# A change to a kernel

A Trainium2 kernel in raw Bass. Each change is traced through the code before it is run; then its result is given, and at the end why.

## The inputs

From the reference program:

~~~python
D_MODEL = 1024
BATCH = 1
SEQ = 512
DEPTH = 1
HEAD_DIM = 64
FOX_HEADS = 8
NSA_HEADS = 8
NSA_KV_HEADS = 2
CMP_BLOCK = 32
CMP_STRIDE = 16
CMP_HIDDEN = 256
SLC_BLOCK = 64
SLC_TOPK = 16
WINDOW = 512
Q_BLOCK = 128
N_GROUPS = 4
EXPERTS_PER_GROUP = 4
N_EXPERTS = N_GROUPS * EXPERTS_PER_GROUP
TOP_K_IN_GROUP = 2
D_EXPERT = 512
RMS_EPS = 1e-6
NEG_INF = -1e30
FORCE_SCORE = 1e4
FOX_W = FOX_HEADS * HEAD_DIM
NSA_W = NSA_HEADS * HEAD_DIM
NSA_KV_W = NSA_KV_HEADS * HEAD_DIM
IN_COLS = (FOX_W, FOX_W, FOX_W, FOX_HEADS,
           NSA_W, NSA_KV_W, NSA_KV_W, NSA_KV_W, NSA_KV_W, NSA_KV_W, NSA_KV_W, 3 * NSA_HEADS,
           D_MODEL, D_MODEL)
D_IN = sum(IN_COLS)
GRID_W = 64
EPS = 1e-6
NEG_INF_2 = -1e30
NA_HEADS = 8
NA_HEAD_DIM = 64
NA_WIN_H = 8
NA_WIN_W = 16
NA_QBLOCK_W = 16
NA_BAND_W = NA_QBLOCK_W + NA_WIN_W
NA_WIDTH = NA_HEADS * NA_HEAD_DIM
MLA_HEADS = 8
MLA_QK_NOPE = 64
MLA_QK_ROPE = 32
MLA_V_DIM = 64
MLA_Q_LORA = 256
MLA_KV_LORA = 128
MLA_QBLOCK = 128
def setup_inputs(seed=0):
    out = dict(first_inputs(seed))
    for name, value in second_inputs(seed + 1).items():
        if name != "x":
            out[name + "_2"] = value
    return out
def setup_inputs(seed=0):
    import zlib
    import numpy as np
    out = dict(_drawn_inputs(seed))
    spreads = {}
    factors = {'fox_q_g': 8.0,
     'fox_k_g': 4.316,
     'nsa_q_g': 8.0,
     'nsa_k_g': 7.517,
     'cmp_k_pos': 2.889,
     'b_group': 2.86,
     'b_router': 8.0,
     'mla_q_norm_g_2': 2.893,
     'ffn2_post_g_2': 3.368}
    for name, (base, spread) in spreads.items():
        noise = np.random.default_rng([zlib.crc32(name.encode()), seed]).standard_normal(out[name].shape)
        drawn = base * np.exp(spread * noise) if base else spread * noise
        out[name] = __import__('jax').numpy.asarray(drawn.astype(out[name].dtype))
    for name, factor in factors.items():
        out[name] = (out[name] * factor).astype(out[name].dtype)
    return out
~~~

## The kernel

This version passes the check below. Parts that the changes do not touch are left out, as marked.

~~~python
import numpy as np
P = 128
T, D = 512, 1024
NT = T // P
KD = D // P
H, DH = 8, 64
NE, NG, EPG, FE = 16, 4, 4, 512
NSLOT_BLOCKS = (2 * T + NE * (P - 1)) // P
F = 2816
NF = F // P
NCMP = 31
NEG = -1e30
RING = 3
SLOT = 4096
LAG = 3
CONSTS = {}
# ... lines 17 to 23 left out
def shape_constants():
# ... lines 25 to 47 left out
    for c0, band in ((0, 0), (16, 8), (48, 32)):
        col = c0 + np.arange(16)
# ... lines 50 to 56 left out
def weight_blocks(w):
    def chunks(m, c0, c1, cols):
        return m[c0 * P:c1 * P, cols].rearrange("(c p) n -> p c n", p=P)
    blocks = {}
    w_in, w_in2 = w["w_in"][0], w["w_in_2"][0]
    first = []
    for lo in (0, 512, 1024, 1544, 2056):
# ... lines 64 to 67 left out
    for lo in (2848, 3360):
        first.append([(0, 512, chunks(w_in, 0, 8, slice(lo, lo + 512)))])
    first.append([(0, 1024, chunks(w["w_fox_up"][0], 0, 4, slice(0, 1024)))])
    for lo in (3872, 4384):
        first.append([(0, 512, chunks(w_in, 0, 8, slice(lo, lo + 512)))])
    first.append([(0, 1024, chunks(w["w_nsa_up"][0], 0, 4, slice(0, 1024)))])
    for lo in (0, 512):
# ... lines 75 to 77 left out
    for lo, hi in ((0, 512), (512, 1024), (1024, 1536), (1536, 1952)):
        mid.append([(0, hi - lo, chunks(w_in2, 0, 8, slice(lo, hi)))])
    mid.append([(0, 768, chunks(w["mla_w_uq_2"][0], 0, 2, slice(0, 768))),
                (1536, 1024, chunks(w["mla_w_ukv_2"][0], 0, 1, slice(0, 1024)))])
# ... lines 82 to 101 stand in the diff
        return nc.alloc_sbuf_tensor(name, shape, dt)
# ... lines 103 to 111 stand in the diff
    rstd = sb("rstd", [P, 32])
    small = sb("small", [P, 1000])
    isml = sb("isml", [P, 64], i32)
    sums = sb("sums", [P, 8])
    nmax = sb("nmax", [P, 8])
    rr = sb("rr", [P, 8])
# ... lines 118 to 124 stand in the diff
        ap = arena[:, at:at + n]
        if len(shape) == 2:
            ap = ap.rearrange("p (a b) -> p a b", a=shape[0])
        if len(shape) == 3:
            ap = ap.rearrange("p (a b c) -> p a b c", a=shape[0], b=shape[1])
        return ap
    def c_(name):
        at, width = CONSTS[name]
# ... lines 133 to 147 left out
    PT = hn[:, :, :].rearrange("p (u a) b -> p u (a b)", u=2).rearrange("p u (j q) -> p u j q", j=4)
# ... lines 149 to 160 left out
    pos_raw = hn[0:32, 0, 0:P]
    gate_sig = carve(0, NT, D)
    mixtmp = carve(4096, 2, 512)
    Xb, XT = carve(0, D), carve(1024, KD, P)
    sg, hb, HTs, Yb = carve(2048, 512), carve(2560, 512), carve(3072, 4, P), carve(3584, D)
# ... lines 166 to 173 stand in the diff
    z3 = carve(13312, NT, 416)
    PB2 = carve(14976, 4, T)
    tab2 = carve(17024, 2, 768)
    sq_na = carve(18560, 4, T)
    rpbs = carve(20608, 64)
# ... lines 179 to 184 left out
    ps = [psum[:, i, :] for i in range(8)]
    Xs = nc.dram_tensor("x_slots", (24 * P, D), f32, kind="Internal").ap()
    Ys = nc.dram_tensor("y_slots", (NSLOT_BLOCKS * P, D), f32, kind="Internal").ap()
    Rp = nc.dram_tensor("rpb_padded", (H * 15, 64), f32, kind="Internal").ap()
    names = """x_in const_in moe_load0 moe_load1 moe_load2 y_stored load0 load1 load2 load3 gain_in0 gain_in1 gain_used head_gain_in pos_in misc_in cn_gain_in
        route_in hn_ready ht_psum ht_ready var_ready root_ready dve_step act_step pool_step
        sumsq z_psum z_evac sq_done sq_used head_ready tr_psum tr_evac k2_ready pos_psum pos_evac cmp_psum
        pos_bias_ready gelu_done cmp2_psum kcn_ready kcn_psum kct_ready
        fox_u fox_l lf_ready gate_raw gates_ready cum_psum cum_ready
# ... lines 194 to 200 stand in the diff
    loaded = [s[f"load{i}"] for i in range(RING)]
    blocks = weight_blocks(w)
    def place(n):
        return n % RING, n // RING
    def released(n, i=0):
        if n < 6:
            return s["z_psum"], 4 * n + 4
        if n < 8:
# ... lines 209 to 221 stand in the diff
        return (s["mla_psum"], 16) if k == 4 else (s["o2_psum"], 8 * (k - 4))
    def arrived(pe, n, i=0):
        slot, use = place(n)
        pe.wait_ge(loaded[slot], 32 * (use + 1) + 32 * i)
# ... lines 226 to 231 stand in the diff
    def half(ap, h):
        return ap[64 * (h % 2):64 * (h % 2) + 64]
    def make_phase(name):
        units, steps, groups, pairs = [], [], [], []
        if name == "first":
# ... lines 237 to 239 left out
        for g, (kind, h) in enumerate(heads):
            groups.append(dict(kind=kind, h=h, first=len(steps)))
            branches = {"fox": ("fox",), "nsa": ("slc", "win", "cmp"), "na": ("na",), "mla": ("mla",)}[kind]
            for br in branches:
                u = len(units)
                unit = dict(pair=g // 2, pv=[], last_of_pair=(br == branches[-1] and h % 2 == 1))
# ... lines 246 to 248 left out
                if kind in ("fox", "nsa") and br != "cmp":
# ... lines 250 to 255 left out
                    for i in range(NT):
                        n = P * (i + 1)
                        steps.append(dict(
# ... lines 259 to 262 left out
                            blocks=[(P * j, P) for j in range(i + 1)], rows=P, dst=P * i))
                    for j in range(NT):
                        unit["pv"].append((v_of(j), (j, P * j, T), (P * j, T), first_br and j == 0, last_br and j == NT - 1))
                elif br == "cmp":
                    for i in range(NT):
                        steps.append(dict(
                            u=u, g=g, lhsT=half(nqT, h)[:, h // 2, P * i:P * i + P], rhs=half(kcT, h)[:, kv, :],
                            keys=NCMP, mask=False, tab=None, const_tab=None, shift=512 + NCMP * i, first=i == 0,
                            last=i == NT - 1, gate=gates[:, 24 * i + 3 * h:24 * i + 3 * h + 1],
                            blocks=[(0, NCMP)], rows=NCMP, dst=P * i))
                    unit["pv"].append((vcmp[:, 64 * kv:64 * kv + 64], (0, 0, T), (0, T), False, True))
                elif kind == "na":
                    q_of = half(qT2, h)[:, h // 2, :]
                    k_of = half(kT2, h)[:, h // 2, :].rearrange("p (r c) -> p r c", r=8)
                    for b in range(4):
                        band = (0, 8, 24, 32)[b]
                        steps.append(dict(
                            u=u, g=g, lhsT=q_of[:, P * b:P * b + P], rhs=k_of[:, :, band:band + 32], keys=256,
                            mask=False, tab=None, const_tab=None, shift=256 * (0, 1, 1, 2)[b], first=b == 0,
                            last=b == 3, gate=None, blocks=[(0, P), (P, P)], rows=P, dst=P * b))
# ... lines 283 to 293 left out
        for unit in units:
            unit["h"] = 0
        at = 0
# ... lines 297 to 305 left out
        ph.update(n0=n_steps, u0=n_units, p0=n_pairs)
# ... lines 307 to 356 left out
    def attend_dve(dve, ph, evac, tables=None):
# ... lines 358 to 366 left out
        for m in range(len(steps) + LAG + 1):
            if m < len(steps):
# ... lines 369 to 379 left out
                nc.vector.tensor_tensor_reduce(
                    out=ph["pb"][:, (n0 + m) % 4, 0:n], in0=ps[(n0 + m) % 3][:, 0:n], in1=bias_of(ph, st), scale=-1.0,
                    scalar=3e38, op0=ALU.add, op1=ALU.min, accum_out=nmax[:, k:k + 1]).then_inc(s["scored"], 1)
# ... lines 383 to 387 left out
    def attend_act(act, ph, evac=None, tables=None):
# ... lines 389 to 391 left out
        for m in range(len(steps) + LAG + 1):
# ... lines 393 to 403 left out
            if 0 <= m - LAG < len(steps):
# ... lines 405 to 410 left out
                nj, rows = len(st["blocks"]), st["rows"]
                src = ps[3 + (n0 + n) % 2][0:rows, 0:P * nj].rearrange("p (j q) -> p j q", j=nj)
# ... lines 413 to 432 left out
    first, na, mla = phases
    def free_tab(eng, ph, g):
        if g >= 2:
            eng.wait_ge(s["scored"], ph["n0"] + ph["groups"][g - 1]["first"])
    def counter():
        return [0]
    def last_block(eng):
        return eng.value_load(isml[0:1, 32:33], min_val=2 * T // P - 1, max_val=NSLOT_BLOCKS - 1)
    block = nc.Block()
    with block, nc.allow_non_contiguous_dma(reason="gains of heads and outputs, a column each"):
        @block.sync
        def _(sp):
            def load(n, pieces, wait=None, sem_of=loaded):
                slot = place(n)[0]
                landed = sem_of[slot] if sem_of is loaded else moe_loaded[(n - AT_MOE) % RING]
                if n >= RING:
                    sem, value = wait or released(n - RING)
                    sp.wait_ge(sem, value)
                if len(pieces) == 1:
                    at, width, src = pieces[0]
                    k = src.shape[1] // 2
                    pieces = [(at, width, src[:, 0:k, :]), (at + k * width, width, src[:, k:, :])]
                for at, width, src in pieces:
                    k, cols = src.shape[1], src.shape[2]
                    if width == 288 and cols == 8:
                        dst = ring[:, slot, 0:k * width].rearrange("p (c n) -> p c n", c=k)[:, :, at:at + cols]
# ... lines 459 to 468 stand in the diff
            for n, pieces in enumerate(blocks["first"]):
                load(n, pieces)
            def expert(b):
                return sp.value_load(isml[0:1, ds(8 + b, 1)] if not isinstance(b, int) else isml[0:1, 8 + b:9 + b],
                                     min_val=0, max_val=NE - 1)
            def expert_weights(k, name, e, wait):
                load(AT_MOE + k, [(0, 512 if name != "w_down" else 1024,
                                   w[name][0][ds(e, 1), :, :].rearrange("o (c p) f -> p (o c) f", p=P))],
                     wait=wait, sem_of=moe_loaded)
            sp.wait_ge(s["routed"], 1)
            last = last_block(sp)
# ... lines 480 to 485 left out
            expert_weights(4, "w_down", e0, (s["gu_psum"], 2))
            with sp.Fori(2, last + 1) as b:
                e = expert(b)
                expert_weights(5, "w_gate", e, (s["gu_psum"], 2 * b - 1))
                expert_weights(6, "w_up", e, (s["gu_psum"], 2 * b))
# ... lines 491 to 511 stand in the diff
            sp.wait_ge(s["out_dma"], 16 * NT)
        @block.gpsimd
        def _(pool):
# ... lines 515 to 548 left out
            for g, last in enumerate((4, 8, 16, 24)):
                pool.wait_ge(s["z_evac"], last)
# ... lines 551 to 578 left out
            for k in range(2):
                for t in range(NT):
                    pool.indirect_dma_start(Xs[:, :], bass.IndirectOffsetOnAxis(ap=isml[:, 4 * k + t:4 * k + t + 1], axis=0),
                                            hn[:, t, :], None).then_inc(s["scattered"], 16)
# ... lines 583 to 586 left out
            last = last_block(pool)
            with pool.Fori(1, last + 1) as b:
                pool.wait_ge(s["xtr_psum"], 2 * b + 2)
                pool.dma_start(Xb, Xs[ds(P * b + P, P), :]).then_inc(s["x_slot"], 16)
                pool.wait_ge(s["yb_ready"], b)
                pool.dma_start(Ys[ds(P * b - P, P), :], Yb).then_inc(s["y_out"], 16)
            pool.wait_ge(s["yb_ready"], last + 1)
            pool.dma_start(Ys[ds(P * last, P), :], Yb).then_inc(s["y_out"], 16)
            pool.wait_ge(s["y_stored"], 1)
            for t in range(NT):
                for k in range(2):
                    n = 2 * t + k
                    if n >= 4:
                        pool.wait_ge(s["res_ready" if k else "y_used"], (4 if k else 0) + t - 1)
                    pool.indirect_dma_start(Yg[:, n % 4, :], None, Ys[:, :], bass.IndirectOffsetOnAxis(
# ... lines 602 to 608 stand in the diff
            pool.wait_ge(s["rpb_in"], 16)
            pool.dma_start(Rp, rpbs[0:120, :]).then_inc(s["rpb_out"], 16)
            pool.wait_ge(s["rpb_out"], 16)
            for h in range(H):
                for r in range(8):
                    src = bass.AP(tensor=Rp.tensor, offset=Rp.offset + 64 * (15 * h + r), ap=[[1, 16], [64, 8], [1, 48]])
# ... lines 615 to 628 left out
        def _(pe):
# ... lines 630 to 642 left out
            pe.wait_ge(s["ht_ready"], 8)
            def project(n, sem, cols, job):
                arrived(pe, n)
                wv = slot_view(n, 8, cols)
# ... lines 647 to 717 left out
            pe.wait_ge(s["pt_ready"], len(first["steps"]))
# ... lines 719 to 736 left out
            pe.wait_ge(s["ht_ready"], 16)
# ... lines 738 to 744 left out
            pe.wait_ge(s["ht_ready"], 24)
# ... lines 746 to 765 left out
            def gate_up(k, i=0):
                for g in range(2):
                    moe_arrived(pe, k + g, i)
                    wv = slot_view(AT_MOE + k + g, 8, 512)
                    for c in range(KD):
                        mm = nc.tensor.matmul(ps[g], XT[:, c, :], wv[:, c, :], start=c == 0, stop=c == KD - 1)
                    mm.then_inc(s["gu_psum"], 1)
# ... lines 773 to 777 left out
            def down(k, i=0):
                moe_arrived(pe, k, i)
                wv = slot_view(AT_MOE + k, 4, 1024)
                for hf in range(2):
                    for c in range(4):
                        mm = nc.tensor.matmul(ps[4 + hf], HTs[:, c, :], wv[:, c, 512 * hf:512 * hf + 512], start=c == 0, stop=c == 3)
                    mm.then_inc(s["y_psum"], 1)
# ... lines 785 to 790 left out
            def gate_up_and_down(b):
# ... lines 792 to 795 left out
                if not (isinstance(b, int) and b == 1):
                    pe.wait_ge(s["yb_ready"], b - 1)
# ... lines 798 to 800 left out
            last = last_block(pe)
            with pe.Fori(2, last + 1) as b:
                gate_up_and_down(b)
            pe.wait_ge(s["hts_ready"], last + 1)
            pe.wait_ge(s["yb_ready"], last)
# ... lines 806 to 848 stand in the diff
                n = AT_MID + q // 4
                if q % 4 == 0:
                    arrived(pe, n)
                cols = 512 if q < 12 else 416
                wv = slot_view(n, 8, cols)
# ... lines 854 to 874 left out
            def norm_sums(k, sq_):
# ... lines 876 to 880 left out
                mm.then_inc(s["nrm_psum"], 1)
# ... lines 882 to 908 left out
            for j in range(16):
                src, h = (qz, j) if j < 8 else (kf, j - 8)
# ... lines 911 to 922 left out
            for hf in range(2):
                arrived(pe, AT_MID + 5 + hf)
                wv = slot_view(AT_MID + 5 + hf, 8, 512)
                for t in range(NT):
                    for k in range(2):
# ... lines 928 to 942 stand in the diff
            def chained(ins):
                steps_done[0] += 1
# ... lines 945 to 950 left out
            def norm_squares(k):
                for t in range(NT):
                    if k == 0:
                        act.wait_ge(s["x_in"], 16 * NT)
                    else:
                        act.wait_ge(s["res_ready"], 4 * (k - 1) + t + 1)
# ... lines 957 to 971 stand in the diff
            act.wait_ge(s["pos_evac"], 1)
            norm_squares(0)
            to_hT(0)
            def z_copy(blk, dst, cols):
                for t in range(NT):
                    j = 4 * blk + t
                    act.wait_ge(s["z_psum"], j + 1)
                    nc.scalar.activation(dst[:, t, :], ps[j % 4][:, 0:cols], ACT.Copy).then_inc(s["z_evac"], 1)
# ... lines 980 to 1003 left out
            def fox_table(g):
# ... lines 1005 to 1008 left out
                nc.scalar.activation(tab[:, g % 2, 0:T], ps[7], ACT.Copy).then_inc(s["fox_tab"], 1)
            attend_act(act, first, tables=fox_table)
            for stage in range(2):
                for q in range(8):
                    hf, t = divmod(q, 4)
# ... lines 1014 to 1023 left out
            def slot_copy(b):
                for h_ in range(2):
                    act.wait_ge(s["xtr_psum"], 2 * b + (h_ + 1))
                    nc.scalar.activation(XT[:, 4 * h_:4 * h_ + 4, :], ps[2 + h_].rearrange("p (c q) -> p c q", c=4),
                                         ACT.Copy).then_inc(s["xt_ready"], 1)
            def expert_block(b):
                act.wait_ge(s["gu_psum"], 2 * b + 1)
                if not (isinstance(b, int) and b == 0):
                    act.wait_ge(s["hb_ready"], b)
                nc.scalar.activation(sg, ps[0], ACT.Silu).then_inc(s["silu_done"], 1)
                slot_copy(b + 1)
                act.wait_ge(s["htr_psum"], b + 1)
                nc.scalar.activation(HTs, ps[6].rearrange("p (c q) -> p c q", c=4), ACT.Copy).then_inc(s["hts_ready"], 1)
# ... lines 1037 to 1063 stand in the diff
                act.wait_ge(s["z2_psum"], q + 1)
                r = q % 4
                dst = (qT2, kT2, v2, z3)[q // 4][:, r, :]
                src = ps[q % 8][:, 0:dst.shape[1]]
                if q < 4:
                    dst = dst.rearrange("p (b r c) -> p r b c", b=4, r=8)
                    src = src.rearrange("p (r b c) -> p r b c", r=8, b=4)
                nc.scalar.activation(dst, src, ACT.Copy, scale=0.125 if q < 4 else 1.0)\
                    .then_inc(s["z2_evac"], 1)
            def squares(ph, dst):
                def evac(u):
                    unit = ph["units"][u]
# ... lines 1076 to 1086 left out
            for c in range(3):
                act.wait_ge(s["cn_psum"], c + 1)
                nc.scalar.activation(cT[:, c, :], ps[c], ACT.Copy).then_inc(s["ct_ready"], 1)
            for t in range(NT):
                for q in range(4):
# ... lines 1092 to 1095 left out
                    else:
# ... lines 1097 to 1100 left out
                        nc.scalar.activation(vm[:, t, :].rearrange("p (h n) -> p h n", h=H)[:, h:h + 4, :],
                                             kv[:, :, 64:128], ACT.Copy).then_inc(s["mla_evac"], 1)
            for j in range(0, 16, 2):
                act.wait_ge(s["mt_psum"], j + 1)
                dst = qTm if j < 8 else kTm
# ... lines 1106 to 1115 stand in the diff
            V = nc.vector
            def chained(ins):
# ... lines 1118 to 1142 left out
            def post_norm(factor):
                row_rstd()
                k = gains_used[0]
                dve.wait_ge(s[f"gain_in{k % 2}"], 16 * (k // 2 + 1))
                for t in range(NT):
                    chained(V.scalar_tensor_tensor(out=hn[:, t, :], in0=hn[:, t, :], scalar=rstd[:, t:t + 1],
                                                   in1=gain[:, k % 2, :], op0=ALU.mult, op1=ALU.mult))
                    V.scalar_tensor_tensor(out=xres[:, t, :], in0=hn[:, t, :], scalar=factor, in1=xres[:, t, :],
                                           op0=ALU.mult, op1=ALU.add).then_inc(s["res_ready"], 1)
                gains_used[0] += 1
                V.memset(nmax[:, 0:1], 0.0).then_inc(s["gain_used"], 1)
# ... lines 1154 to 1158 left out
            def head_norm(g):
                n = 32 if g < 3 else 16
                src = sq if g < 3 else sq[:, :, 0:256]
# ... lines 1162 to 1303 left out
            V.tensor_tensor(rt[:, 0:64], M[0], M[1], ALU.add).then_inc(s["chosen"], 1)
            gd = rt[:, 1024:1040].rearrange("p (t n) -> p t n", t=R)
            chained(V.tensor_tensor(gd, logits[:, :, 0:4], bc(top_g, 4), ALU.subtract))
            V.tensor_tensor(rt[:, 1040:1044], top2, top1, ALU.subtract).then_inc(s["exp_in"], 1)
# ... lines 1308 to 1344 left out
            def hidden(b):
                dve.wait_ge(s["silu_done"], b + 1)
                dve.wait_ge(s["gu_psum"], 2 * b + 2)
                V.tensor_tensor(hb, ps[1], sg, ALU.mult).then_inc(s["hb_ready"], 1)
            def y_copy(b):
                dve.wait_ge(s["y_psum"], 2 * b + 2)
                if not (isinstance(b, int) and b == 0):
                    dve.wait_ge(s["y_out"], 16 * b)
                V.tensor_copy(Yb, psum[:, 4:6, :].rearrange("p a b -> p (a b)")).then_inc(s["yb_ready"], 1)
# ... lines 1354 to 1356 left out
            last = last_block(dve)
# ... lines 1358 to 1361 left out
            dve.wait_ge(s["y_out"], 16 * last + 16)
            V.tensor_copy(Yb[0:1, 0:1], psum[0:1, 4, 0:1]).then_inc(s["y_stored"], 1)
            for t in range(NT):
                for k in range(2):
                    n = 2 * t + k
                    dve.wait_ge(s[f"y_back{n % 4}"], 16 * (n // 4 + 1))
                    if k:
                        dve.wait_ge(s["y_used"], t + 1)
# ... lines 1370 to 1389 stand in the diff
            zsq = carve(20672, 256)
            for t in range(NT):
                for k, (a, b_) in enumerate(((0, 256), (256, 384))):
                    ins = V.tensor_tensor_reduce(out=zsq[:, 0:b_ - a], in0=z3[:, t, a:b_], in1=z3[:, t, a:b_], scale=1.0,
                                                 scalar=0.0, op0=ALU.mult, op1=ALU.add, accum_out=ss[:, 16 + 4 * k + t:17 + 4 * k + t])
# ... lines 1395 to 1403 left out
            def na_table(g):
# ... lines 1405 to 1408 left out
                src = ps[7][:, 0:384].rearrange("p (j u) -> p j u", j=8)
# ... lines 1410 to 1415 left out
            dve.wait_ge(s["nrm_psum"], 1)
# ... lines 1417 to 1446 left out
            for j in range(1, 16, 2):
                dve.wait_ge(s["mt_psum"], j + 1)
                dst = qTm if j < 8 else kTm
                V.tensor_copy(dst[0:96, j % 8, :], ps[j % 3][0:96]).then_inc(s["mt_dve"], 1)
            dve.wait_ge(s["mla_tab"], 1)
            attend_dve(dve, mla, copy_out(mla, hT[:, 4:8, :], 988))
            dve.wait_ge(s["nrm_psum"], 2)
            variance(rstd[:, 28:32], ps[7][:, 4:8], 512).then_inc(s["var_ready"], 1)
            inverse_root(rstd[:, 28:32])
            for q in range(8):
                hf, t = divmod(q, 4)
                f_ = hn[:, t, 512 * hf:512 * hf + 512]
                dve.wait_ge(s["o2_psum"], 2 * q + 1)
                chained(V.tensor_scalar(f_, ps[(2 * q) % 6], rstd[:, 24 + t:25 + t], None, ALU.mult))
                dve.wait_ge(s["o2_psum"], 2 * q + 2)
# ... lines 1462 to 1470 stand in the diff
        "ffn1_post_g_2", "mix_pre_g_2", "w_in_2", "na_rpb_2", "mla_q_norm_g_2", "mla_w_uq_2", "mla_kv_norm_g_2",
        "mla_w_ukv_2", "na_out_norm_g_2", "mla_out_norm_g_2", "w_out_2", "mix_post_g_2", "ffn2_pre_g_2",
# ... lines 1473 to 1490 left out
~~~

## The check

Each version is built for the chip and then run in the instruction-level simulator with its race detector on. The run must end, and the outputs must be finite and agree with the reference within bounds. A version can fail by a data race, a semaphore race, a deadlock, NaN or inf, wrong values, a read of memory that it has not written, or a refusal by the build. The simulator fills memory that was never written with NaN and refuses most reads of bytes that still belong to an earlier tile.

## Change 1, to the kernel above

~~~diff
--- before.py
+++ after.py
@@ -82,20 +82,16 @@
     for lo in (0, 512):
         mid.append([(0, 512, chunks(w["w_out_2"][0], 0, 8, slice(lo, lo + 512)))])
     blocks["mid"] = mid
-    for n in ("1", "2"):
-        blocks["down" + n] = [[(0, 512, chunks(w[f"ffn{n}_w_down_2"][0], c0, c1, slice(half, half + 512)))]
-                              for half in (0, 512) for c0, c1 in DOWN_SPLIT]
     return blocks
-DOWN_SPLIT = ((0, 8), (8, 16), (16, NF))
-N_FIRST, N_MID, N_GU, N_DOWN = 16, 7, NF // 2, 6
-AT_MOE = N_FIRST
-AT_FFN1 = AT_MOE
-AT_MID = AT_FFN1 + N_GU + N_DOWN
-AT_FFN2 = AT_MID + N_MID
+N_FIRST = 16
+AT_MOE = AT_MID = N_FIRST
+HALF = NF // 2
+UNITS = HALF + (HALF + 1) // 2
+RAW = 4
 def build_blocks(nc, w, out):
     import concourse.bass as bass
     from concourse import mybir
-    f32, i32 = mybir.dt.float32, mybir.dt.int32
+    f32, i32, f32r = mybir.dt.float32, mybir.dt.int32, mybir.dt.float32r
     ALU, ACT, AX = mybir.AluOpType, mybir.ActivationFunctionType, mybir.AxisListType
     ds = bass.ds
     def sb(name, shape, dt=f32):
@@ -103,9 +99,7 @@
     def view(ap, dims, off=0):
         return bass.AP(tensor=ap.tensor, offset=ap.offset + off, ap=[ap.ap[0]] + dims)
     const = sb("const", [P, NCONST])
-    ring = sb("ring", [P, RING, SLOT])
     xres = sb("xres", [P, NT, D])
-    hT = sb("hT", [P, KD, T])
     hn = sb("hn", [P, NT, D])
     gain = sb("gain", [P, 2, D])
     ss = sb("ss", [P, 32])
@@ -118,7 +112,14 @@
     cmp_w2 = sb("cmp_w2", [P, 2, 2, DH])
     w_route = sb("w_route", [P, KD, 20])
     AR = 21880
-    arena = sb("arena", [P, AR])
+    slab_at = (nc.sbuf_base + 31) // 32 * 32
+    slab = sb("slab", [P, RING * SLOT + KD * T + AR])
+    ring = slab[:, 0:RING * SLOT].rearrange("p (s n) -> p s n", s=RING)
+    hT = slab[:, RING * SLOT:RING * SLOT + KD * T].rearrange("p (k t) -> p k t", k=KD)
+    ARENA = RING * SLOT + KD * T
+    arena = slab[:, ARENA:]
+    def parts(name, at, *shape):
+        return nc.alloc_sbuf_tensor_at(name, [P] + list(shape), f32r, offset=slab_at + 4 * at)
     def carve(at, *shape):
         n = int(np.prod(shape))
         assert at + n <= AR, (at, shape)
@@ -166,8 +167,11 @@
     Yg = carve(4608, 4, D)
     rt = carve(8704, 2048)
     zeros = cmp_w2[:, :, :, :].rearrange("p a b c -> p (a b c)")
-    hid = carve(0, NF, T)
-    sgb = carve(NF * T, 2, T)
+    w_hi, w_lo = parts("w_hi", 0, 2, 2048), parts("w_lo", SLOT, 2, 2048)
+    hT_hi, hT_lo = parts("hT_hi", 2 * SLOT, KD, T), parts("hT_lo", 3 * SLOT, KD, T)
+    hid_hi, hid_lo = parts("hid_hi", ARENA, HALF, T), parts("hid_lo", ARENA + HALF * T, HALF, T)
+    sgb = carve(2 * HALF * T, 2, T)
+    raw = carve(AR - RAW * 2048, RAW, 2048)
     qT2, kT2, Vband = carve(0, 4, T), carve(2048, 4, T), carve(4096, 4, 1024)
     v2 = carve(8192, NT, 512)
     xrev = carve(10240, H, 384)
@@ -194,7 +198,7 @@
         tab_psum fox_tab nsa_tab na_tab mla_tab score_psum scored expd recd scaled pt_psum pt_ready pv_psum o_evac o_sq
         mix_psum mix_sig mixed res_ready route_psum chosen exp_in exp_out routed zero_ready zero_out scattered x_slot xtr_psum xt_ready
         gu_psum silu_done hb_ready htr_psum hts_ready y_psum yb_ready y_out y_back0 y_back1 y_back2 y_back3 y_used
-        ff_psum ff_silu ff_hid fd_block fd_psum f_evac
+        raw0 raw1 raw2 raw3 split_hi split_lo unit_done ff_silu gated hid_high ff_hid fd_psum f_evac hT_low_ready
         z2_psum z2_evac rpb_in rpb_pad rpb_out rpb_zero xrev_in band_in cn_ready cn_psum ct_ready
         mla_psum mla_evac roped mt_psum mt_act mt_dve nrm_psum o2_psum out_dma vm_free""".split()
     s = {n: nc.alloc_semaphore(n) for n in names}
@@ -209,13 +213,6 @@
             return s["cmp_psum"], 2 * (n - 5)
         if n < N_FIRST:
             return s["mix_psum"], (4, 8, 16, 20, 24, 32, 36, 40)[n - 8]
-        for f, at in ((0, AT_FFN1), (1, AT_FFN2)):
-            k = n - at
-            if 0 <= k < N_GU:
-                return s["ff_psum"], NF * f + 2 * k + 2
-            if N_GU <= k < N_GU + N_DOWN:
-                half, part = divmod(k - N_GU, 3)
-                return (s["fd_block"], 4 * f + 2 * half + part + 1) if part < 2 else (s["fd_psum"], 8 * f + 4 * half + 4)
         k = n - AT_MID
         if k < 4:
             return s["z2_psum"], 4 * k + 4
@@ -226,6 +223,29 @@
     moe_loaded = [s[f"moe_load{i}"] for i in range(RING)]
     def moe_arrived(pe, k, i=0):
         pe.wait_ge(moe_loaded[k % RING], 32 * (k // RING + 1) + 32 * i)
+    raw_in = [s[f"raw{i}"] for i in range(RAW)]
+    def unit_used(eng, g, v, i=0):
+        if v == UNITS - 1:
+            eng.wait_ge(s["fd_psum"], 8 * g + 8)
+        else:
+            eng.wait_ge(s["unit_done"], i + ((UNITS - 1) * g + v + 1))
+    def split_high(g, v, i=0):
+        act, u = nc.scalar, UNITS * g + v
+        act.wait_ge(raw_in[u % RAW], 32 * (u // RAW + 1) + (i * 8))
+        if v >= 2:
+            unit_used(act, g, v - 2, i)
+        elif g % 2:
+            unit_used(act, g - 1, UNITS + v - 2)
+        act.activation(w_hi[:, u % 2, :], raw[:, u % RAW, :], ACT.Copy).then_inc(s["split_hi"], 1)
+    def split_low(g, v, i=0):
+        dve, u = nc.vector, UNITS * g + v
+        dve.wait_ge(s["split_hi"], i + (u + 1))
+        dve.tensor_tensor(w_lo[:, u % 2, :], raw[:, u % RAW, :], w_hi[:, u % 2, :].bitcast(f32), ALU.subtract)\
+            .then_inc(s["split_lo"], 1)
+    def products(out, high, low, by_high, by_low, first, last):
+        nc.tensor.matmul(out, high, by_high, start=first, stop=False)
+        nc.tensor.matmul(out, high, by_low, start=False, stop=False)
+        return nc.tensor.matmul(out, low, by_high, start=False, stop=last)
     def slot_view(n, chunks, width, at=0):
         slot = place(n)[0]
         return ring[:, slot, at:at + chunks * width].rearrange("p (c n) -> p c n", c=chunks)
@@ -459,10 +479,6 @@
                     else:
                         dst = ring[:, slot, at:at + k * width].rearrange("p (c n) -> p c n", c=k)[:, :, 0:cols]
                     sp.dma_start(dst, src).then_inc(landed, 16)
-            def load_gu(n, name, b, wait=None):
-                gu = w[name][0]
-                load(n, [(2048 * g, 256, gu[:, ds(b * 256 + g * F, 256)].rearrange("(c p) n -> p c n", p=P))
-                         for g in range(2)], wait=wait)
             for t in range(NT):
                 sp.dma_start(xres[:, t, :], w["x"][0, t * P:(t + 1) * P, :]).then_inc(s["x_in"], 16)
             sp.dma_start(const[:, :], w["consts"]).then_inc(s["const_in"], 16)
@@ -491,21 +507,34 @@
                 before = expert(b - 1)
                 expert_weights(7, "w_down", before, (s["y_psum"], 2 * b - 2))
             expert_weights(5, "w_down", expert(last), (s["gu_psum"], 2 * last + 1))
-            def ffn(f, at, name):
-                for b in range(3):
-                    load_gu(at + b, name + "_w_gu_2", b,
-                            ((s["gu_psum"], 2 * last + 2), (s["y_psum"], 2 * last), (s["y_psum"], 2 * last + 2))[b] if f == 0 else None)
+            def ffn_half(g, name):
+                gu, down, first_chunk = w[name + "_w_gu_2"][0], w[name + "_w_down_2"][0], HALF * (g % 2)
+                def unit(v, sources, i=0):
+                    u = UNITS * g + v
+                    if v >= 3 or g:
+                        sp.wait_ge(s["split_lo"], i + max(1, u + 1 - RAW))
+                    for at, src in sources:
+                        k, cols = src.shape[1], src.shape[2]
+                        sp.dma_start(raw[:, u % RAW, at:at + k * cols].rearrange("p (c n) -> p c n", c=k), src)\
+                            .then_inc(raw_in[u % RAW], 16)
+                def gate_up_unit(v, i=0):
+                    unit(v, [(1024 * k, gu[:, ds(i * P + ((first_chunk + v) * P + k * F), P)].rearrange("(c p) n -> p c n", p=P))
+                             for k in range(2)], i)
+                for v in range(3):
+                    gate_up_unit(v)
                 with sp.Fori(0, 2) as i:
-                    for q in range(3):
-                        load_gu(at + 3 + q, name + "_w_gu_2", 3 * i + (3 + q), (s["ff_psum"], 6 * i + (NF * f + 2 * q + 2)))
-                for b in (9, 10):
-                    load_gu(at + b, name + "_w_gu_2", b)
-                for k, pieces in enumerate(blocks["down" + name[-1]]):
-                    load(at + N_GU + k, pieces)
-            ffn(0, AT_FFN1, "ffn1")
+                    for q in range(4):
+                        gate_up_unit(3 + q, 4 * i)
+                for j in range(0, HALF, 2):
+                    rows = down[(first_chunk + j) * P:(first_chunk + min(j + 2, HALF)) * P, :].rearrange("(c p) n -> p c n", p=P)
+                    unit(HALF + j // 2, [(512 * rows.shape[1] * k, rows[:, :, 512 * k:512 * k + 512]) for k in range(2)])
+            ffn_half(0, "ffn1")
+            ffn_half(1, "ffn1")
             for k, pieces in enumerate(blocks["mid"]):
-                load(AT_MID + k, pieces)
-            ffn(1, AT_FFN2, "ffn2")
+                load(AT_MID + k, pieces, wait=(s["fd_psum"], 16) if k < RING else None)
+            sp.wait_ge(s["nrm_psum"], 2)
+            ffn_half(2, "ffn2")
+            ffn_half(3, "ffn2")
             for t in range(NT):
                 sp.wait_ge(s["res_ready"], 4 * 4 + t + 1)
                 sp.dma_start(out[0, t * P:(t + 1) * P, :], xres[:, t, :]).then_inc(s["out_dma"], 16)
@@ -602,7 +631,7 @@
                         ap=isml[:, 4 * k + t:4 * k + t + 1], axis=0)).then_inc(s[f"y_back{n % 4}"], 16)
             for k in range(2, 5):
                 load_gain(k)
-            pool.wait_ge(s["fd_psum"], 8)
+            pool.wait_ge(s["fd_psum"], 16)
             nc.gpsimd.memset(rpbs[0:120, :], 0.0).then_inc(s["rpb_zero"], 1)
             pool.wait_ge(s["rpb_zero"], 1)
             pool.dma_start(rpbs[0:120, 16:47], w["na_rpb_2"][0].rearrange("h a b -> (h a) b")).then_inc(s["rpb_in"], 16)
@@ -806,43 +835,56 @@
             down(2, last)
             pe.wait_ge(s["yb_ready"], last + 1)
             pe.wait_ge(s["xt_ready"], 2 * last + 4)
-            def ffn(f, at):
-                def chunk_pair(n, j, k, i=0):
-                    arrived(pe, n, i)
-                    wv = ring[:, place(n)[0], :].rearrange("p (g c n) -> p g c n", g=2, c=8)
-                    for q in range(2):
-                        if k + q >= 3:
-                            pe.wait_ge(s["ff_hid"], j + (NF * f + q - 2))
-                        for g in range(2):
-                            for c in range(KD):
-                                mm = nc.tensor.matmul(ps[2 * ((k + q) % 3) + g], wv[:, g, c, P * q:P * q + P], hT[:, c, :],
-                                                      start=c == 0, stop=c == KD - 1)
-                        mm.then_inc(s["ff_psum"], 1)
-                chunk_pair(at, 0, 0)
-                chunk_pair(at + 1, 2, 2)
-                with pe.Fori(0, 3) as i:
-                    for q in range(3):
-                        chunk_pair(at + 2 + q, 6 * i + (4 + 2 * q), 4 + 2 * q, i)
-                for hf in range(2):
-                    for part, (c0, c1) in enumerate(DOWN_SPLIT):
-                        n = at + N_GU + 3 * hf + part
-                        arrived(pe, n)
-                        if part == 0 and hf == 0:
-                            pe.wait_ge(s["ff_hid"], NF * f + NF)
-                        wv = slot_view(n, c1 - c0, 512)
-                        for t in range(NT):
-                            for c in range(c0, c1):
-                                mm = nc.tensor.matmul(ps[4 * hf + t], hid[:, c, P * t:P * t + P], wv[:, c - c0, :],
-                                                      start=c == 0, stop=c == NF - 1)
-                            if part == 2:
-                                mm.then_inc(s["fd_psum"], 1)
-                            elif t == NT - 1:
-                                mm.then_inc(s["fd_block"], 1)
-                if f == 0:
-                    pe.wait_ge(s["f_evac"], 8)
+            def ffn_half(g):
+                base = HALF * g
+                evac = 24 * (g // 2) + 8 * (g % 2)
+                def gate_up_unit(v, i=0):
+                    u = UNITS * g + v
+                    pe.wait_ge(s["split_lo"], i + (u + 1))
+                    if v >= 2:
+                        pe.wait_ge(s["ff_hid"], i + (base + v - 1))
+                    elif g % 2:
+                        pe.wait_ge(s["f_evac"], evac - 8 + 2 * v + 2)
+                    for k in range(2):
+                        for c in range(KD):
+                            col = 1024 * k + P * c
+                            mm = products(ps[2 * (v % 2) + k], w_hi[:, u % 2, col:col + P], w_lo[:, u % 2, col:col + P],
+                                          hT_hi[:, c, :], hT_lo[:, c, :], c == 0, c == KD - 1)
+                    mm.then_inc(s["unit_done"], 1)
+                for v in range(3):
+                    gate_up_unit(v)
+                with pe.Fori(0, 2) as i:
+                    for q in range(4):
+                        gate_up_unit(3 + q, 4 * i)
+                for j in range(0, HALF, 2):
+                    v = HALF + j // 2
+                    u = UNITS * g + v
+                    n = min(2, HALF - j)
+                    pe.wait_ge(s["split_lo"], u + 1)
+                    if j == 0 and g % 2:
+                        pe.wait_ge(s["f_evac"], evac)
+                    if j > 0:
+                        pe.wait_ge(s["ff_hid"], base + HALF)
+                    else:
+                        pe.wait_ge(s["ff_hid"], base + HALF - 1)
+                    for m in (4, 5, 6, 7, 0, 1, 2, 3) if j == 0 else range(8):
+                        t, hf = divmod(m, 2)
+                        if j == 0 and m == 0:
+                            pe.wait_ge(s["ff_hid"], base + HALF)
+                        for c in range(j, j + n):
+                            col = 512 * (n * hf + c - j)
+                            mm = products(ps[m], hid_hi[:, c, P * t:P * t + P], hid_lo[:, c, P * t:P * t + P],
+                                          w_hi[:, u % 2, col:col + 512], w_lo[:, u % 2, col:col + 512],
+                                          c == 0, c == HALF - 1)
+                        if j + n == HALF:
+                            mm.then_inc(s["fd_psum"], 1)
+                    if j + n < HALF:
+                        mm.then_inc(s["unit_done"], 1)
             to_features(3)
-            pe.wait_ge(s["ht_ready"], 32)
-            ffn(0, AT_FFN1)
+            pe.wait_ge(s["hT_low_ready"], 8)
+            ffn_half(0)
+            ffn_half(1)
+            pe.wait_ge(s["f_evac"], 16)
             to_features(4)
             pe.wait_ge(s["ht_ready"], 40)
             for q in range(16):
@@ -928,15 +970,16 @@
                         j = 8 * hf + 2 * t + k
                         bank = j % 6
                         if j >= 6:
-                            pe.wait_ge(s["f_evac"], 8 + (j - 6) // 2 + 1)
+                            pe.wait_ge(s["f_evac"], 16 + (j - 6) // 2 + 1)
                         for c in range(4):
                             mm = nc.tensor.matmul(ps[bank], hT[:, 4 * k + c, P * t:P * t + P], wv[:, 4 * k + c, :],
                                                   start=c == 0, stop=c == 3)
                         mm.then_inc(s["o2_psum"], 1)
-            pe.wait_ge(s["f_evac"], 16)
+            pe.wait_ge(s["f_evac"], 24)
             to_features(5)
-            pe.wait_ge(s["ht_ready"], 48)
-            ffn(1, AT_FFN2)
+            pe.wait_ge(s["hT_low_ready"], 16)
+            ffn_half(2)
+            ffn_half(3)
         @block.scalar
         def _(act):
             steps_done, roots = counter(), counter()
@@ -957,15 +1000,15 @@
                     nc.scalar.activation(hn[:, t, :], xres[:, t, :], ACT.Square, accum_out=ss[:, t:t + 1])\
                         .then_inc(s["sumsq"], 1)
                 root(rstd[:, 0:NT])
-            def to_hT(k):
+            def to_hT(k, dst=hT):
                 for m in range(8):
                     act.wait_ge(s["ht_psum"], 8 * k + m + 1)
                     t, h_ = divmod(m, 2)
-                    nc.scalar.activation(hT[:, 4 * h_:4 * h_ + 4, P * t:P * t + P],
+                    nc.scalar.activation(dst[:, 4 * h_:4 * h_ + 4, P * t:P * t + P],
                                          ps[m].rearrange("p (c q) -> p c q", c=4), ACT.Copy).then_inc(s["ht_ready"], 1)
-            def post_squares(base):
+            def post_squares(evacuated):
                 for t in range(NT):
-                    act.wait_ge(s["f_evac"], base + 4 + t + 1)
+                    act.wait_ge(s["f_evac"], evacuated(t))
                     nc.scalar.activation(arena[:, t * D:t * D + D], hn[:, t, :], ACT.Square, accum_out=ss[:, t:t + 1])\
                         .then_inc(s["sumsq"], 1)
                 root(rstd[:, 0:NT])
@@ -1037,27 +1080,42 @@
             act.wait_ge(s["routed"], 1)
             slot_copy(0)
             expert_block(0)
-            with act.Fori(1, last_block(act) + 1) as b:
+            last = last_block(act)
+            with act.Fori(1, last + 1) as b:
                 expert_block(b)
+            act.wait_ge(s["yb_ready"], last + 1)
+            split_high(0, 0)
             norm_squares(2)
-            to_hT(3)
-            def ffn(f):
-                def chunk(j, k):
-                    act.wait_ge(s["ff_psum"], j + (NF * f + 1))
-                    if k >= 2:
-                        act.wait_ge(s["ff_hid"], j + (NF * f - 1))
-                    nc.scalar.activation(sgb[:, k % 2, :], ps[2 * (k % 3)], ACT.Silu).then_inc(s["ff_silu"], 1)
-                for j in range(4):
-                    chunk(j, j)
-                with act.Fori(0, 3) as i:
-                    for q in range(6):
-                        chunk(6 * i + (4 + q), 4 + q)
-                for m in range(8):
-                    hf, t = divmod(m, 4)
-                    act.wait_ge(s["fd_psum"], 8 * f + m + 1)
-                    nc.scalar.activation(hn[:, t, 512 * hf:512 * hf + 512], ps[m], ACT.Copy).then_inc(s["f_evac"], 1)
-                post_squares(16 * f)
-            ffn(0)
+            split_high(0, 1)
+            to_hT(3, hT_hi)
+            def ffn_half(g):
+                base = HALF * g
+                def chunk(v, i=0):
+                    act.wait_ge(s["unit_done"], i + ((UNITS - 1) * g + v + 1))
+                    if v >= 2:
+                        act.wait_ge(s["ff_hid"], i + (base + v - 1))
+                    nc.scalar.activation(sgb[:, v % 2, :], ps[2 * (v % 2)], ACT.Silu).then_inc(s["ff_silu"], 1)
+                    split_high(g, v + 2, i)
+                    act.wait_ge(s["gated"], i + (base + v + 1))
+                    at = hid_hi[:, v, :] if isinstance(i, int) else hid_hi[:, ds(i + v, 1), :].rearrange("p a q -> p (a q)")
+                    nc.scalar.activation(at, sgb[:, v % 2, :], ACT.Copy).then_inc(s["hid_high"], 1)
+                for v in range(3):
+                    chunk(v)
+                with act.Fori(0, 2) as i:
+                    for q in range(4):
+                        chunk(3 + q, 4 * i)
+                for v in range(HALF + 2, UNITS):
+                    split_high(g, v)
+                if g % 2 == 0:
+                    split_high(g + 1, 0)
+                    for m in range(8):
+                        t, hf = divmod(m, 2)
+                        act.wait_ge(s["fd_psum"], 8 * g + m + 1)
+                        nc.scalar.activation(hn[:, t, 512 * hf:512 * hf + 512], ps[m], ACT.Copy).then_inc(s["f_evac"], 1)
+                    split_high(g + 1, 1)
+            ffn_half(0)
+            ffn_half(1)
+            post_squares(lambda t: 8 + 2 * t + 2)
             norm_squares(3)
             to_hT(4)
             for q in range(16):
@@ -1106,10 +1164,14 @@
                 nc.scalar.activation(dst[0:96, j % 8, :], ps[j % 3][0:96], ACT.Copy).then_inc(s["mt_act"], 1)
             attend_act(act, mla, squares(mla, sq_mla))
             root(rstd[:, 28:32])
-            post_squares(8)
+            post_squares(lambda t: 16 + 4 + t + 1)
+            split_high(2, 0)
             norm_squares(4)
-            to_hT(5)
-            ffn(1)
+            split_high(2, 1)
+            to_hT(5, hT_hi)
+            ffn_half(2)
+            ffn_half(3)
+            post_squares(lambda t: 32 + 2 * t + 2)
         @block.vector
         def _(dve):
             steps_done, roots, gains_used, norms = counter(), counter(), counter(), counter()
@@ -1370,20 +1432,47 @@
                     V.scalar_tensor_tensor(out=xres[:, t, :], in0=Yg[:, n % 4, :], scalar=wts[:, 4 * k + t:4 * k + t + 1],
                                            in1=xres[:, t, :], op0=ALU.mult, op1=ALU.add)\
                         .then_inc(s["res_ready" if k else "y_used"], 1)
+            split_low(0, 0)
             norm_rows()
             free_gain(16)
-            def ffn(f, gain_at):
-                def chunk(j, k):
-                    dve.wait_ge(s["ff_silu"], j + (NF * f + 1))
-                    V.tensor_tensor(hid[:, j, :] if isinstance(j, int) else hid[:, ds(j, 1), :].rearrange("p a q -> p (a q)"),
-                                    ps[2 * (k % 3) + 1], sgb[:, k % 2, :], ALU.mult).then_inc(s["ff_hid"], 1)
-                for j in range(4):
-                    chunk(j, j)
-                with dve.Fori(0, 3) as i:
-                    for q in range(6):
-                        chunk(6 * i + (4 + q), 4 + q)
-                post_norm(0.5)
-            ffn(0, 3)
+            split_low(0, 1)
+            def low_features(k):
+                for m in range(8):
+                    t, h_ = divmod(m, 2)
+                    part = slice(4 * h_, 4 * h_ + 4), slice(P * t, P * t + P)
+                    dve.wait_ge(s["ht_ready"], 8 * k + m + 1)
+                    V.tensor_tensor(hT_lo[:, part[0], part[1]], ps[m].rearrange("p (c q) -> p c q", c=4),
+                                    hT_hi[:, part[0], part[1]].bitcast(f32), ALU.subtract).then_inc(s["hT_low_ready"], 1)
+            low_features(3)
+            def ffn_half(g):
+                base = HALF * g
+                def chunk(v, i=0):
+                    dve.wait_ge(s["ff_silu"], i + (base + v + 1))
+                    V.tensor_tensor(sgb[:, v % 2, :], ps[2 * (v % 2) + 1], sgb[:, v % 2, :], ALU.mult).then_inc(s["gated"], 1)
+                    split_low(g, v + 2, i)
+                    dve.wait_ge(s["hid_high"], i + (base + v + 1))
+                    lo, hi = (a[:, v, :] if isinstance(i, int) else a[:, ds(i + v, 1), :].rearrange("p a q -> p (a q)")
+                              for a in (hid_lo, hid_hi))
+                    V.tensor_tensor(lo, sgb[:, v % 2, :], hi.bitcast(f32), ALU.subtract).then_inc(s["ff_hid"], 1)
+                for v in range(3):
+                    chunk(v)
+                with dve.Fori(0, 2) as i:
+                    for q in range(4):
+                        chunk(3 + q, 4 * i)
+                for v in range(HALF + 2, UNITS):
+                    split_low(g, v)
+                if g % 2 == 0:
+                    split_low(g + 1, 0)
+                    split_low(g + 1, 1)
+                else:
+                    for m in range(8):
+                        t, hf = divmod(m, 2)
+                        part = hn[:, t, 512 * hf:512 * hf + 512]
+                        dve.wait_ge(s["fd_psum"], 8 * g + m + 1)
+                        V.tensor_tensor(part, ps[m], part, ALU.add).then_inc(s["f_evac"], 1)
+            ffn_half(0)
+            ffn_half(1)
+            post_norm(0.5)
             norm_rows()
             free_gain(20)
             dve.wait_ge(s["z2_evac"], 16)
@@ -1462,9 +1551,14 @@
                 V.scalar_tensor_tensor(out=f_, in0=ps[(2 * q + 1) % 6], scalar=rstd[:, 28 + t:29 + t], in1=f_,
                                        op0=ALU.mult, op1=ALU.add).then_inc(s["f_evac"], 1)
             post_norm(1.0)
+            split_low(2, 0)
             norm_rows()
             free_gain(24)
-            ffn(1, 7)
+            split_low(2, 1)
+            low_features(5)
+            ffn_half(2)
+            ffn_half(3)
+            post_norm(0.5)
 _INS = ["x", "norm_mix_g", "w_in", "b_forget", "fox_q_g", "fox_k_g", "nsa_q_g", "nsa_k_g", "cmp_k_w1", "cmp_k_w2",
         "cmp_k_pos", "cmp_v_w1", "cmp_v_w2", "cmp_v_pos", "w_fox_up", "w_nsa_up", "w_out", "norm_ffn_g", "w_group",
         "b_group", "w_router", "b_router", "w_gate", "w_up", "w_down", "ffn1_pre_g_2", "ffn1_w_gu_2", "ffn1_w_down_2",
~~~

### Trace

1. Hunks in diff order.
   - Constants: `HALF` = 11, `UNITS` = 17, `RAW` = 4, `AT_MID` = 16.
   - Allocation: `ring`, `hT` and `arena` become slices of one `slab`; `parts` lays f32r tensors over it.
   - Carves: `w_hi`, `w_lo`, `hT_hi`, `hT_lo`, `hid_hi`, `hid_lo`, `sgb`, `raw`.
   - Semaphores: ten names added, `ff_psum` and `fd_block` removed, ffn branches of `released` dropped.
   - Helpers: `unit_used`, `split_high`, `split_low`, `products`.
   - SP: `ffn_half`, new waits on the mid loads, `nrm_psum` 2 before ffn2.
   - Pool: `fd_psum` 8 becomes 16.
   - PE, ACT, DVE: half-wise ffn, shifted `f_evac` values, low features.

2. Layout in fp32 words. Ring is 0..12288, hT 12288..16384, arena from 16384. `w_hi` is ring slot 0, `w_lo` slot 1, `hT_hi` slot 2, and `hT_lo` the bytes of `hT`. In the arena, `hid_hi` is 0..5632, `hid_lo` 5632..11264, `sgb` 11264..12288, `raw` 13688..21880 = AR. The new carves are mutually disjoint. The large total is unchanged: 12288 + 4096 + 21880 words as before. The placement relies on `slab_at` equalling the slab's real start, and `sb("slab", ...)` is the next allocation after it is computed. The exact padding rule is not printed.

3. Raw ring. Does a load overwrite a piece still being split? Unit u uses slot u%4. Units 0,1,2 load without a wait. Unit 3 waits `split_lo` 1, more than it needs. In the loop v=3, trip two is u=7 and waits 4+1=5; slot 3 needs 4. v=4 trip two, u=8, waits 5 and needs 5. v=6 trip two, u=10, waits 4+3=7, exact. Tail u=16 waits 13, exact. DVE's `split_lo` follows `split_hi`, so ACT's read of raw is covered too.

4. Raw arrival. Each unit adds 32. `32 * (u // RAW + 1) + (i * 8)` with i=4 adds 32, matching one further use of the slot. Unit 17 has slot 1, use 4, value 160; units 1,5,9,13,17 supply exactly 160. Two units sharing a semaphore are never in flight together, because the later issue waits for the earlier split. The DMA page's warning about shared semaphores is therefore met.

5. Shapes. A gate/up piece is 8×128 = 1024 words, at 0 and 1024. PE reads `1024 * k + P * c`. A down pair puts half k at `512 * 2 * k`, and PE reads `512 * (n * hf + c - j)`. The last unit, j=10, has n=1: pieces at 0 and 512, read at `512 * hf`. `split_high` still copies 2048 words, and words 1024..2047 of slot 0 hold unit 12's data. They are written, finite and unused. Columns: g odd starts at chunk 11, trips cover v=3..10, so chunks 0..21 are all taken.

6. Weight slots u%2. `split_high(g, v)` for v>=2 waits for unit v-2. Units 0..15 give `unit_done` 16 per half and unit 16 gives `fd_psum`, matching `unit_used`. For g=1, v=0: u=17, slot 1, and the wait `UNITS + v - 2` = 15 is slot 1's last user (`unit_done` 16). For v=1: u=18, slot 0, waits `fd_psum` 8 for unit 16. `w_lo` is covered because DVE waits `split_hi`. ACT order is 0,1, then 2..12 in chunks, then 13..16; DVE's is the same.

7. Is the first write in g=0 safe against MoE weights? ACT waits `yb_ready` last+1, which follows `y_psum` of the last block and so every PE read of the ring. `hT_hi` and `hT_lo` come later on ACT and DVE. In g=2, `post_squares(lambda t: 16 + 4 + t + 1)` ends at `f_evac` 24, hence `o2_psum` 16, the last use of ring and `hT` in the mid part.

8. A chunk's handshakes. ACT: `unit_done`, Silu into `sgb`, split v+2, wait `gated`, write `hid_hi`. DVE: `ff_silu`, in-place product, split v+2, wait `hid_high`, write `hid_lo`. Could they block each other? ACT's split precedes its `gated` wait, and DVE's product precedes its `split_hi` wait; unit v+2's raw needs only older splits. There is no cycle. `sgb` v%2 is reused after `ff_hid` base+v-1, which is chunk v-2. DVE's reread of its own product is ordered through `gated` and `hid_high`, as the Trainium skill on VectorE demands for same-engine read-after-write.

9. PSUM banks. Gate/up uses 2*(v%2) and the next. Unit v waits `ff_hid` for v-2. For g=1, v=0 waits `f_evac` 2 (banks 0,1) and v=1 waits 4 (banks 2,3); down waits 8. For g=3 these are 26, 28, 32. At j=0, banks 4..7 go first after `ff_hid` base+10, which covers chunks 0 and 1; bank 0 waits base+11, so chunks 9 and 10 have left banks 0..3. For g=0 and 2, `hT_low_ready` 8 and 16 follow both reads of all eight transposed banks. Each bank holds one group, with `start` at c==0 of the first product only, as the Trainium skill on PSUM wants.

10. `f_evac` totals: g0 ACT 8, g1 DVE 16, o2 24, g2 32, g3 40. PE's o2 waits use 16+, `post_squares` 10..16, 21..24 and 34..40. DVE's increments come after `fd_psum` from PE, which waited for ACT's eight, so no value is ambiguous. The add reads `hn` written by ACT through that same chain.

11. Does `post_squares` in g=1 trample live `hid_hi`? It writes arena 0..4096, chunks 0..7, possibly while PE runs the last unit. That unit reads only c=10, at 5120..5632 and in `hid_lo`. No overlap.

12. Mid loads: the first three wait `fd_psum` 16, after all reads of `w_hi`, `w_lo` and `hT_hi`. n=16 wants 192 on `loaded[1]`; n=1,4,7,10,13,16 give 6×32. Pool's `rpbs` at 20608 lies in raw slot 3, idle at `fd_psum` 16.

13. Raw loads of ffn2 start at `nrm_psum` 2 and cover `z3`, `PB2`, `tab2` and `sq_na`. The norm sums come after MLA's squares, and afterwards the printed output products and their evacuation read `hT`, ring, PSUM, `rstd` and `hn`. `sq_mla` and some MLA views are left out and cannot be placed. For g=0, SP has passed `gu_psum` 2*last+1, and printed MoE carves end at 10752.

14. Operands. Every f32r matmul input is written by ACT or DVE into an f32r tensor, and subtractions read it back by `bitcast(f32)`. Dropping only low×low keeps nearly fp32 precision. Outputs are fp32, 512 columns. DVE's two-input ops take at most one PSUM input.

15. Weighing. No count or lifetime examined disagrees. The riskiest new access is the ffn2 raw load over MLA's arena, closed by `sp.wait_ge(s["nrm_psum"], 2)`; next is the aliasing through `slab_at`. The forecast is a pass, with residual doubt on unprinted carves and on builder rules for f32r.

Verdict before the run: it passes the check (chance of passing: 79 in 100).

### Result

The version passed the check.

## Why change 1 passed

A near version failed with a data race:

~~~text
RaceCondition: Single-core race (core 0)
WRITE(slab) without proper synchronization with prior op WRITE(slab) that updates raw3 to 16, but this WRITE only waited on raw3 >= 0. Both are SDMA packets (numbered per (queue, engine) ring, over the whole run, in the order their producers registered them): prior is packets on HWDGE queue of SP (qSPDynamicHW) engines 0,1,2,3,4,5,6,7,8,9,10,11,12,13,14,15 (#139 on engine 0); current is packets on HWDGE queue of SP (qSPDynamicHW) engines 0,1,2,3,4,5,6,7,8,9,10,11,12,13,14,15 (#147 on engine 0): same ring (engine 0), but no packet from #139 up to (not including) #147 carries DMB or WB, and a bi [cut]
[cut]
~~~

From that version to this one:

~~~diff
--- before.py
+++ after.py
@@ -510,8 +510,8 @@
             def ffn_half(g, name):
                 gu, down, first_chunk = w[name + "_w_gu_2"][0], w[name + "_w_down_2"][0], HALF * (g % 2)
-                def unit(v, sources, i=0, number=None):
+                def unit(v, sources, i=0):
                     u = UNITS * g + v
-                    if u >= RAW:
-                        sp.wait_ge(s["split_lo"], i + (u + 1 - RAW))
+                    if v >= 3 or g:
+                        sp.wait_ge(s["split_lo"], i + max(1, u + 1 - RAW))
                     for at, src in sources:
                         k, cols = src.shape[1], src.shape[2]
~~~

The easiest place to break is the reuse of the four `raw` slots inside `sp.Fori(0, 2)`. The `if` in `unit` is decided once, while the loop body is written out, from the static `u`; only `i` changes between trips. `gate_up_unit(3 + q, 4 * i)` with g = 0 and q = 0 has u = 3, but in the second trip it is really unit 7, again in slot 3.

The near version tested `if u >= RAW`. That is false for 3, so the body's first unit (q = 0) had no wait in either trip, and unit 7 could be written over unit 3. The message agrees: the prior write "updates raw3 to 16", unit 3's first piece, and the later one "only waited on raw3 >= 0". Likely the later one is unit 7's first piece: #139 to #147 is eight, and units 3 to 6 issue eight DMAs if each is one packet per engine.

Here `if v >= 3 or g` puts the wait in the body, and `i + max(1, u + 1 - RAW)` gives 1 in trip one and 5 in trip two. Unit 3's split needs `split_lo` 4, and that split follows its arrival. The rule comes from the message and from the DMA page: the same queue does not order two DMAs that write the same bytes.

The trace in hindsight. The forecast was right. Step 3 decided it: it ran the body for both trips, giving unit 3 a wait of 1 and "u=7 waits 4+1=5; slot 3 needs 4". Recounted, u=8 waits 5, u=10 waits 7 and u=16 waits 13, each enough. Step 4 adds that units sharing a raw semaphore are not in flight together, the very point the near version broke.

Step 2 rested on a guess that `slab_at` is the slab's real start, and step 13 on left-out MLA views and `sq_mla`; the pass settles both for the simulator only. The builder's acceptance of the f32r operands is settled too. Behaviour on a chip is not run.

To carry over. When a DMA ring is refilled in a runtime loop, check that a build-time `if` on the first trip's unit number does not drop the slot-reuse wait that later trips need, and work out the wait value for each trip.
